# A change to a kernel

A Trainium2 kernel in raw Bass. Each change is traced through the code before it is run; then its result is given, and at the end why.

## The inputs

From the reference program:

~~~python
D_MODEL = 2048
BATCH = 1
SEQ = 256
DEPTH = 1
HEAD_DIM = 128
MIX_WIDTH = D_MODEL
A_HEADS = MIX_WIDTH // (2 * HEAD_DIM)
B_HEADS = MIX_WIDTH // (2 * HEAD_DIM)
A_WIDTH = A_HEADS * HEAD_DIM
B_WIDTH = B_HEADS * HEAD_DIM
DIFF_DIM = HEAD_DIM // 2
IN_WIDTH = 3 * A_WIDTH + 3 * B_WIDTH
DILATED_CONFIGS = ((128, 1), (512, 4), (2048, 16))
ROPE_THETA = 500000.0
ROPE_FRACTION = 4
D_FF = ((-(-8 * D_MODEL // 3) + 255) // 256) * 256
Q_BLOCK = 128
RMS_EPS = 1e-6
SUBLN_EPS = 1e-5
NEG_INF = -1e30
FOX_HEADS = 8
FOX_HD = 128
FOX_WIDTH = FOX_HEADS * FOX_HD
MLSTM_HEADS = 4
MLSTM_DQK = 128
MLSTM_DV = 256
MLSTM_QK_WIDTH = MLSTM_HEADS * MLSTM_DQK
MLSTM_V_WIDTH = MLSTM_HEADS * MLSTM_DV
MLSTM_CHUNK = 64
D_FF_2 = 5632
CONV_W = 3
EPS = 1e-6
OFF_FQ = 0
OFF_FK = OFF_FQ + FOX_WIDTH
OFF_FV = OFF_FK + FOX_WIDTH
OFF_FF = OFF_FV + FOX_WIDTH
OFF_MQ = OFF_FF + FOX_HEADS
OFF_MK = OFF_MQ + MLSTM_QK_WIDTH
OFF_MV = OFF_MK + MLSTM_QK_WIDTH
OFF_MO = OFF_MV + MLSTM_V_WIDTH
def setup_inputs(seed=0):
    out = dict(first_inputs(seed))
    for name, value in second_inputs(seed + 1).items():
        if name != "x":
            out[name + "_2"] = value
    return out
def setup_inputs(seed=0):
    import zlib
    import numpy as np
    out = dict(_drawn_inputs(seed))
    spreads = {}
    factors = {'lambda_qk': 8.0,
     'subln': 3.917,
     'norm_ffn': 3.302,
     'q_norm_g_2': 4.08,
     'k_norm_g_2': 3.201,
     'm_i_bias_2': 64.0,
     'conv_b_2': 4.135}
    for name, (base, spread) in spreads.items():
        noise = np.random.default_rng([zlib.crc32(name.encode()), seed]).standard_normal(out[name].shape)
        drawn = base * np.exp(spread * noise) if base else spread * noise
        out[name] = __import__('jax').numpy.asarray(drawn.astype(out[name].dtype))
    for name, factor in factors.items():
        out[name] = (out[name] * factor).astype(out[name].dtype)
    return out
~~~

## The kernel

This version passes the check below. Parts that the changes do not touch are left out, as marked.

~~~python
from contextlib import ExitStack
import math
import concourse.bass as bass
from concourse import mybir
F32 = mybir.dt.float32
F32R = mybir.dt.float32r
ALU = mybir.AluOpType
ACT = mybir.ActivationFunctionType
X = mybir.AxisListType.X
P = 128
D = 2048
S = 256
NT = S // P
KT = D // P
HEADS = 8
M_HEADS = 4
M_DV = 256
HALF = HEADS * P
FF = 5632
# ... lines 20 to 24 left out
UK = 2
W = 512
NS = 4
# ... lines 28 to 35 left out
NG = HEADS + 2 * M_HEADS
G_ATTN, G_FFN, G_FINAL, G_NORM1, G_NORM2 = (KT * j for j in range(5))
G_SUBLN, G_Q, G_K, G_M = 5 * KT, 5 * KT + 1, 5 * KT + 2, 5 * KT + 3
N_GAIN = G_M + 2 * M_HEADS
CONV_T = 2 * FF // P
def plan():
    phases, unit, by_act, by_dve = {}, 0, 0, 0
    def add(name, units, act, dve):
# ... lines 44 to 66 stand in the diff
HEAD_STEPS = (0, 1, 4, 5, 8)
LAST_DIL_STEPS = (1, 2, 4, 5, 7)
MLSTM_STEPS = (1, 3, 7, 8, 12)
FOX_M_STEPS, FOX_A_STEPS = (2, 3, 6, 7, 9), (2, 3, 5, 6, 7)
N_SPLIT = PH["out_b"][0] + NS
N_CONST = 5 + NS
N_SMALL = 21
X_BEHIND = (0, 2, 3)
START_BANKS = (4, 5, 6, 7, 2, 3, 4, 5)
FREE = 3
def at(i, c, step):
    return c if i is None else i * step + c
class Head:
    def __init__(self, i, first, per):
        self.i, self.first, self.per = i, first, per
    def num(self, scale=1, c=0):
# ... lines 83 to 91 left out
        self.qk_T = one("qk_T")
# ... lines 93 to 105 left out
        self.ms = one("ms")
        self.rstd = one("rstd")
# ... lines 108 to 111 left out
def two_blocks(nc, a, out):
    ctx = ExitStack()
    with ctx:
        def sb(name, shape, dt=F32):
            return ctx.enter_context(nc.sbuf_tensor(name, [P, *shape], dt))
        def sem(name):
            return ctx.enter_context(nc.semaphore(name))
        x = sb("x", [NT, D])
        xT_hi, xT_lo = sb("xT_hi", [KT * S], F32R), sb("xT_lo", [KT * S], F32R)
        yT_hi, yT_lo = sb("yT_hi", [KT * S], F32R), sb("yT_lo", [KT * S], F32R)
        raw = [sb(f"raw{j}", [UK, W]) for j in range(NS)]
        w_hi = [sb(f"w_hi{j}", [UK, W], F32R) for j in range(NS)]
        w_lo = [sb(f"w_lo{j}", [UK, W], F32R) for j in range(NS)]
        z1, z2 = sb("z1", [NT, C3]), sb("z2", [NT, C3])
        ident, tri, ones = sb("ident", [P]), sb("tri", [P]), sb("ones", [P])
# ... lines 127 to 132 left out
        conv = sb("conv", [4 * CONV_T])
# ... lines 134 to 141 left out
        prob = sb("prob", [NT * 2 * S])
# ... lines 143 to 145 left out
        junk = sb("junk", [W])
        neg_max, top = sb("neg_max", [NT, 2]), sb("top", [NT])
        den, rden = sb("den", [2, NT]), sb("rden", [2, NT])
        coef, floor = sb("coef", [NT]), sb("floor", [NT])
        head_ss, head_ms, head_rstd = sb("head_ss", [4]), sb("head_ms", [4]), sb("head_rstd", [4])
        eps_diff, eps_mlstm, eps_fox = (sb(n, [4]) for n in ("eps_diff", "eps_mlstm", "eps_fox"))
        part_ss = sb("part_ss", [NT, 4])
# ... lines 153 to 159 stand in the diff
        gates_T = y[0:NG, 0, :]
        h_norm = prob[:, 2 * S:4 * S].rearrange("p (t n) -> p t n", t=NT)
# ... lines 162 to 176 stand in the diff
        fresh = [z2f[:, 2 * D + g * NT * W:2 * D + (g + 1) * NT * W].rearrange("p (t n) -> p t n", t=NT) for g in range(2)]
        merged = z1f[:, 0:NT * D].rearrange("p (t n) -> p t n", t=NT)
        gm_buf = z1f[:, NT * D:NT * (D + W)].rearrange("p (t n) -> p t n", t=NT)
        ga_buf = [[z2[:, 0, 0:W], z2[:, 1, 0:W]], [z2[:, 0, HALF:HALF + W], z2[:, 0, 2 * HALF:2 * HALF + W]],
                  [z1f[:, NT * (D + W):][:, t * W:(t + 1) * W] for t in range(NT)], [gm_buf[:, t, :] for t in range(NT)]]
        conv_rows = z2f[0:CONV_T, 0:4 * P].rearrange("p (j c) -> p j c", j=4)
        lam_in = z2f[:, 4 * P:6 * P].rearrange("p (j c) -> p j c", j=4)
        lam_prod = z2f[:, 6 * P:7 * P].rearrange("p (j c) -> p j c", j=2)
        gain_rows = z2f[:, 7 * P:9 * P].rearrange("p (j c) -> p j c", j=2)
        sq_out0, sq_out1 = (v[:, D:3 * D].rearrange("p (t n) -> p t n", t=NT) for v in (z2f, z1f))
        raw_landed = [sem(f"raw_landed{j}") for j in range(NS)]
        hi_ready, lo_ready = sem("hi_ready"), sem("lo_ready")
        slot_used = sem("slot_used")
        by_act, by_dve = sem("evac_by_act"), sem("evac_by_dve")
        x_landed = [sem(f"x_landed{j}") for j in range(4)]
        rows_landed, ident_landed = sem("rows_landed"), sem("ident_landed")
        small_landed, gate_w_landed, final_landed = sem("small_landed"), sem("gate_w_landed"), sem("final_landed")
        const_set = sem("const_set")
        rows_T, gain_ready, gain_step = sem("rows_T"), sem("gain_ready"), sem("gain_step")
        kt_T, kt_hi, kt_lo = sem("kt_T"), sem("kt_hi"), sem("kt_lo")
        x_sq, part_sq, ss_ready = sem("x_sq"), sem("part_sq"), sem("ss_ready")
# ... lines 198 to 208 stand in the diff
        cum_done, cum_read, decay_ready = sem("cum_done"), sem("cum_read"), sem("decay_ready")
        diag_ready, decay_bc, den_part, floor_ready = sem("diag_ready"), sem("decay_bc"), sem("den_part"), sem("floor_ready")
        norm_step, gates_copied = sem("norm_step"), sem("gates_copied")
        x2_ready, warm = sem("x2_ready"), sem("warm")
        stored = sem("stored")
        hb = HeadSems(sem, "diff", ("masked", "raw_max"))
        ha = HeadSems(sem, "dil", ("raw_max", "coef", "mixed", "sq", "ms", "rstd"))
        hm = HeadSems(sem, "mlstm", ("rope",))
        hf = HeadSems(sem, "fox", ("rope", "row_max", "coef", "mixed"))
        block = ctx.enter_context(nc.Block())
        ds = bass.ds
        def rows(w, k0=0, k1=None):
            r = w[k0:w.shape[0] if k1 is None else k1].rearrange("(u k p) n -> u p k n", k=UK, p=P)
            return [r[j] for j in range(r.shape[0])]
        def nothing(u):
            pass
        def multiplied(name, i, units, step):
            return slot_used, at(i, NS + PH[name][0] + units, step)
        def evac_free(sem_, name, col, i, g):
            return sem_, at(i, FREE + PH[name][col] + 2 * g - 2, 4)
        BY_ACT, BY_DVE = 1, 2
        SUMMED = {base: PH[name][BY_DVE] for base, name in ((KT, "out_a"), (2 * KT, "ffn1_down2"), (4 * KT, "out2"))}
        CAUSAL_COLS = ((0, 0, P), (1, P, S))
        @block.sync
        def _(sp):
# ... lines 234 to 243 left out
            def heads_turn(name, i, c0, behind=None):
                cols = a["w_in"][0][:, c0:c0 + C3].rearrange("(u k p) (c n) -> u k p c n", k=UK, p=P, c=3)
                n = PH[name][0]
                for g in range(2):
                    for u in range(8):
                        src = [cols[u][k][:, :, ds(at(i, g * P, 2 * P), P)] for k in range(UK)]
# ... lines 250 to 256 left out
            def stream(name, loops, parts):
                step = sum(len(units) for units, _, _ in parts)
# ... lines 259 to 295 left out
            for i in range(2):
                for j in range(8):
                    n = PH["out_b"][0] + j
                    src, c = rows(w_out, HALF, D)[j % 4], (2 * i + j // 4) * W
# ... lines 300 to 310 left out
            def ffn(name, w_gate, w_up, up0, w_down):
                f0 = 0
                for t, width in enumerate(THIRDS):
                    stream(f"{name}_up{t}", width // W, [
                        (rows(w_gate), lambda i: i * W + f0, W), (rows(w_up), lambda i: i * W + (up0 + f0), W)])
                    pairs(f"{name}_down{t}", 2, rows(w_down, f0, f0 + width), 0, W)
                    f0 += width
# ... lines 318 to 328 left out
            for g in range(4):
                cols = slice(g * W, (g + 1) * W)
                sp.wait_ge(by_dve, FREE + PH["ffn2_down2"][BY_DVE] + 2 * g + 2)
# ... lines 332 to 334 left out
        def _(pe):
            def by_token(acc, src, kt, n, k, width, first, last):
                hi, lo = src
                for t in range(NT):
                    q = slice(kt * S + t * P, kt * S + (t + 1) * P)
                    o = acc[t][:, 0:width]
                    pe.matmul(o, hi[:, q], w_hi[n % NS][:, k, 0:width], start=first, stop=False)
# ... lines 342 to 357 stand in the diff
                    pe.wait_ge(*also)
                for u in range(units):
                    n = PH[name][0] + u0 + u
                    if ready:
                        ready(u)
# ... lines 363 to 372 stand in the diff
                return lambda u: pe.wait_ge(kt_lo, base + UK * (u + 1))
            def turn_qk(s, h):
                pe.wait_ge(s.staged, h.upto())
                if s is hm:
                    pe.wait_ge(hm.y_lo, h.num(2, FREE))
                for c in range(2):
                    for t in range(NT):
                        mm = pe.transpose(ps[4][:, c * S + t * P:c * S + (t + 1) * P], stage[:, t, c, :], ident[:])
                mm.then_inc(s.qk_T, 1)
            def turn_p(s, src, blocks):
                for j, c in enumerate(blocks):
                    mm = pe.transpose(ps[4][:, j * P:(j + 1) * P], src[:, c:c + P], ident[:])
                mm.then_inc(s.p_T, 1)
            def values(s, h, z, col, width, blocks):
# ... lines 387 to 389 left out
                for t in range(NT):
                    keys = [kt for kt in range(2) if (t, kt) in blocks]
                    for kt in keys:
                        j = blocks[t, kt]
                        mm = pe.matmul(ps[7][:, t * width:(t + 1) * width], pT[:, j * P:(j + 1) * P],
                                       z[:, kt, ds(col, width)], start=kt == keys[0], stop=kt == keys[-1])
                mm.then_inc(s.pv, 1)
            def turn_y(s, h, bank, c0, tiles):
                pe.wait_ge(s.y, h.upto(2))
                for e in range(tiles):
                    for t in range(NT):
                        c = c0 + e * S + t * P
                        mm = pe.transpose(bank[:, c:c + P], y[:, t, e * P:(e + 1) * P], ident[:])
# ... lines 403 to 407 left out
            def start_T(j):
                for c in range(2):
                    for t in range(NT):
                        kt = 2 * j + c
                        mm = pe.transpose(ps[START_BANKS[j]][:, c * S + t * P:c * S + (t + 1) * P], x[:, t, kt * P:(kt + 1) * P], ident[:])
# ... lines 413 to 484 left out
                def behind(u):
                    diff_head(u + 6, Head(i, -2, 2))
                    diff_head(u - 2, Head(i, -1, 2))
                    diff_head(u - 10, Head(i, 0, 2))
                heads_turn("in_b", i, behind)
            def behind(u):
                diff_head(u + 6, Head(0, 6, 0))
                diff_head(u - 2, Head(0, 7, 0))
                dil_head(u - 10, Head(0, 0, 0))
            heads_turn("in_a", 0, behind)
            with pe.Fori(1, 4) as i:
                def behind(u):
                    dil_head(u + 6, Head(i, -2, 2))
                    dil_head(u - 2, Head(i, -1, 2))
                    dil_head(u - 10, Head(i, 0, 2))
                heads_turn("in_a", i, behind)
            def behind(u):
                dil_head(u + 6, Head(0, 6, 0))
                dil_head(u, Head(0, 7, 0), LAST_DIL_STEPS)
# ... lines 504 to 547 left out
                    def up_turn(i, behind):
                        for g in range(2):
                            group(up, i, 16, g, 8, xT, 0, evac_free(by_dve, up, BY_DVE, i, g), ready=tiles_ready(KT), behind=behind)
                    def behind(u):
                        if u == 1 and t == 0:
                            turn_x(3, KT)
                    up_turn(0, behind)
                    with pe.Fori(1, n_fg) as i:
                        def behind(u):
                            if u == 1:
                                turn_act(up, fg0 - 1, i)
                        up_turn(i, behind)
                    def first(u):
                        if u == 1:
                            pe.wait_ge(by_dve, FREE + PH[down][BY_DVE])
                            turn_act(up, fg0 - 1, n_fg)
                    def act_ready(u):
                        pe.wait_ge(tok_lo, FREE + 2 * (fg0 + u // 2 + 1))
# ... lines 566 to 575 left out
            def behind(u):
                if u == 1:
                    turn_x(3, 2 * KT)
# ... lines 579 to 601 left out
            def behind(u):
                if u == 0:
                    gates()
                if u == 3:
                    gates_back()
                if u == 8:
                    cumulate()
# ... lines 609 to 611 left out
            with pe.Fori(0, 4) as i:
                h = Head(i, 0, 1)
                def behind(u):
# ... lines 615 to 622 left out
                    if u == u_scores:
                        pe.wait_ge(hm.qkT, h.upto(2))
                        for t, c, n in CAUSAL_COLS:
                            mm = pe.matmul(ps[6][:, c:c + n], qkT[:, 0, t * P:(t + 1) * P], qkT[:, 1, 0:n], start=True, stop=True)
# ... lines 627 to 636 left out
            def fox_head(u, h, at_units):
# ... lines 638 to 640 left out
                if u == u_scores:
                    pe.wait_ge(hf.qkT, h.upto(2))
                    pe.wait_ge(diag_ready, h.upto(2, 2 * M_HEADS + 2))
                    for t, c, n in CAUSAL_COLS:
                        pe.matmul(ps[6][:, c:c + n], qkT[:, 0, t * P:(t + 1) * P], qkT[:, 1, 0:n], start=True, stop=False)
                        for kt in range(t + 1):
                            mm = pe.matmul(ps[6][:, c + kt * P:c + (kt + 1) * P], ones[:], diag[:, kt, :],
# ... lines 648 to 656 left out
            pe.wait_ge(hm.y_lo, FREE + 2 * M_HEADS)
            with pe.Fori(0, 4) as i:
                def behind(u):
                    fox_head(u, Head(i, 0, 1), FOX_M_STEPS)
                group("gate_m", i, 12, 0, 8, xT, 0, (by_act, at(i, FREE + PH["gate_m"][BY_ACT] - 2, 2)), behind=behind,
                      also=(hf.y_lo, Head(i, 0, 1).num(1, FREE)))
                group("gate_m", i, 12, 1, 4, yT, HEADS, (by_dve, at(i, FREE + PH["gate_m"][BY_DVE], 2)), behind=behind, u0=8)
            pe.wait_ge(by_act, FREE + PH["gate_a"][BY_ACT])
            with pe.Fori(0, 2) as i:
                def behind(u):
                    for g in range(2):
                        fox_head(u - 8 * g, Head(i, M_HEADS + g, 2), FOX_A_STEPS)
                for g in range(2):
                    group("gate_a", i, 16, g, 8, xT, 0, evac_free(by_act, "gate_a", BY_ACT, i, g), behind=behind,
                          also=(by_dve, FREE + PH["gate_a"][BY_DVE]) if g else None)
            pe.wait_ge(by_act, FREE + PH["proj_a"][BY_ACT] - 2)
            merge = 3 * KT, (fresh_ready, 0)
# ... lines 674 to 707 stand in the diff
            def split(n, i, step, width=W):
                loads = UK if n < N_SPLIT else 1
                before = 0 if n < N_SPLIT else (UK - 1) * N_SPLIT // NS
                act.wait_ge(raw_landed[n % NS], at(i, 16 * (loads * (n // NS + 1) + before), 16 * loads * step // NS))
                act.wait_ge(slot_used, at(i, n + 1, step))
                nc.scalar.activation(w_hi[n % NS][:, :, 0:width], raw[n % NS][:, :, 0:width], ACT.Copy).then_inc(hi_ready, 1)
            def turn(name, i, units, behind=nothing, width=W, ahead=True):
                for u in range(units):
                    if ahead or u + NS < units:
                        split(PH[name][0] + NS + u, i, units, width if u + NS < units else W)
                    behind(u)
# ... lines 719 to 721 left out
            def start_tile(kt):
# ... lines 723 to 725 left out
                nc.scalar.activation(xT_hi[:, kt * S:(kt + 1) * S], ps[START_BANKS[kt // 2]][:, kt % 2 * S:(kt % 2 + 1) * S],
                                     ACT.Copy, scale=gain[:, G_ATTN + kt:G_ATTN + kt + 1]).then_inc(kt_hi, 1)
# ... lines 728 to 733 left out
            def evac(name, i, g, dst, col, width, scale, func=ACT.Copy, step=16):
                act.wait_ge(*multiplied(name, i, 8 * (g + 1), step))
                for t in range(NT):
                    o = dst[t] if isinstance(dst, list) else dst[:, t, ds(col, width)]
                    nc.scalar.activation(o, pair[g][t][:, 0:width], func,
                                         scale=scale[:, t:t + 1]).then_inc(by_act, 1)
# ... lines 740 to 746 left out
            def squares(s, h, width, scale):
                act.wait_ge(s.rden, h.upto())
                act.wait_ge(s.pv, h.upto())
                for t in range(NT):
                    nc.scalar.activation(junk[:, t * width:(t + 1) * width], ps[7][:, t * width:(t + 1) * width], ACT.Square,
                                         scale=scale[:, t:t + 1], accum_out=head_ss[:, t:t + 1]).then_inc(s.sq, 1)
# ... lines 753 to 806 left out
                def behind(u):
                    diff_head(u + 6, Head(i, -2, 2))
                    diff_head(u - 2, Head(i, -1, 2))
                    diff_head(u - 10, Head(i, 0, 2))
                    heads_out(u, "in_b", i, z1)
                turn("in_b", i, 16, behind, WH)
            act.wait_ge(gain_ready, 3)
            def behind(u):
                diff_head(u + 6, Head(0, 6, 0))
                diff_head(u - 2, Head(0, 7, 0))
                dil_head(u - 10, Head(0, 0, 0))
                heads_out(u, "in_a", 0, z2)
            turn("in_a", 0, 16, behind, WH)
            with act.Fori(1, 4) as i:
                def behind(u):
                    dil_head(u + 6, Head(i, -2, 2))
                    dil_head(u - 2, Head(i, -1, 2))
                    dil_head(u - 10, Head(i, 0, 2))
                    heads_out(u, "in_a", i, z2)
                turn("in_a", i, 16, behind, WH)
            def behind(u):
                dil_head(u + 6, Head(0, 6, 0))
                dil_head(u, Head(0, 7, 0), LAST_DIL_STEPS)
# ... lines 830 to 866 left out
                    def hi_part(fg, i):
                        act.wait_ge(tok_T, at(i, fg + 1, 1))
                        for b in range(2):
                            nc.scalar.activation(yT_hi[:, ds(at(i, (2 * b - 4) * S, 4 * S), 2 * S)], ps[4 + b][:], ACT.Copy).then_inc(tok_hi, 1)
                    def behind(u):
                        if u == 1 and t == 0:
                            x_hi(3, KT, xT_hi, G_FFN)
                        if u == 8:
                            gate_tanh(0)
                    turn(up, 0, 16, behind)
                    with act.Fori(1, n_fg) as i:
                        def behind(u):
                            if u == 2:
                                hi_part(fg0 - 1, i)
                            if u == 8:
                                gate_tanh(i)
                        turn(up, i, 16, behind)
                    def first(u):
                        if u == 2:
                            hi_part(fg0 - 1, n_fg)
# ... lines 887 to 933 left out
            with act.Fori(0, 4) as i:
                h = Head(i, 0, 1)
                def behind(u):
# ... lines 937 to 939 left out
                    if u == 4:
# ... lines 941 to 943 left out
                        for t in range(NT):
                            nc.scalar.activation(floor[:, t:t + 1], f_sum[:, t, ds(h.num(1, HEADS + M_HEADS), 1)], ACT.Exp, scale=-1.0,
                                                 bias=neg_max[:, 0, t:t + 1]).then_inc(floor_ready, 1)
# ... lines 947 to 975 left out
            with act.Fori(0, 4) as i:
                def behind(u):
                    fox_head(u, Head(i, 0, 1), FOX_M_STEPS)
                    if u == 7:
                        act.wait_ge(by_dve, at(i, FREE + PH["gate_m"][BY_DVE], 2))
                        evac("gate_m", i, 0, gm_buf, 0, W, half_rstd2, ACT.Tanh, 12)
                turn("gate_m", i, 12, behind)
            act.wait_ge(by_dve, FREE + PH["gate_a"][BY_DVE])
            for i in range(2):
                def behind(u):
                    for g in range(2):
                        fox_head(u - 8 * g, Head(i, M_HEADS + g, 2), FOX_A_STEPS)
                        if u == 8 * g + 7:
                            evac("gate_a", i, g, ga_buf[2 * i + g], 0, W, half_rstd2, ACT.Tanh)
                turn("gate_a", i, 16, behind)
            residual("proj_a", 4, 3 * KT, xT_hi, None)
            def behind(u):
                if u == 1:
                    x_hi(3, 3 * KT, xT_hi, None)
            residual("out2", 8, 4 * KT, yT_hi, G_NORM2, 2, also=behind)
            def ffn2():
# ... lines 997 to 1021 stand in the diff
                        own(u, 0)
# ... lines 1023 to 1035 stand in the diff
            ffn2()
        @block.vector
        def _(dve):
            v = nc.vector
            def f32(t):
                return t.bitcast(F32)
            def split(n, i, step, width=W):
# ... lines 1043 to 1051 stand in the diff
            dve.wait_ge(rows_T, 1)
            v.tensor_copy(gain[:, 0:KT], ps[0][:, 0:KT]).then_inc(gain_ready, 1)
            dve.wait_ge(gain_ready, 1)
            def start_tiles(u):
                for kt in (2 * u, 2 * u + 1):
                    dve.wait_ge(kt_hi, 2 * u + 2)
                    c = slice(kt * S, (kt + 1) * S)
                    v.scalar_tensor_tensor(xT_lo[:, c], ps[START_BANKS[kt // 2]][:, kt % 2 * S:(kt % 2 + 1) * S],
                                           gain[:, G_ATTN + kt:G_ATTN + kt + 1], f32(xT_hi[:, c]), ALU.mult, ALU.subtract).then_inc(kt_lo, 1)
            for u in range(NS):
                start_tiles(u)
                split(u, None, 0, WH)
            def parameters():
# ... lines 1065 to 1069 left out
                v.tensor_copy(conv[:], ps[5][:, 0:4 * CONV_T]).then_inc(gain_ready, 1)
# ... lines 1071 to 1144 left out
                def behind(u):
                    diff_head(u + 6, Head(i, -2, 2))
                    diff_head(u - 2, Head(i, -1, 2))
                    diff_head(u - 10, Head(i, 0, 2))
                turn("in_b", i, 16, behind, WH)
            def behind(u):
                diff_head(u + 6, Head(0, 6, 0))
                diff_head(u - 2, Head(0, 7, 0))
                dil_head(u - 10, Head(0, 0, 0))
            turn("in_a", 0, 16, behind, WH)
            with dve.Fori(1, 4) as i:
                def behind(u):
                    dil_head(u + 6, Head(i, -2, 2))
                    dil_head(u - 2, Head(i, -1, 2))
                    dil_head(u - 10, Head(i, 0, 2))
# ... lines 1160 to 1166 left out
                def behind(u):
                    if i == 0:
                        dil_head(u + 6, Head(0, 6, 0))
                        dil_head(u, Head(0, 7, 0), LAST_DIL_STEPS)
                    for g in range(2):
                        if u == 4 * g + 3:
                            add_in_place("out_b", i, g, 4)
# ... lines 1174 to 1231 left out
                    def behind(u):
                        if u == 1 and t == 0:
                            x_lo(3, KT, xT_hi, xT_lo, G_FFN)
                            sum_squares(0)
                        own(u, 0)
                    turn(up, 0, 16, behind)
                    with dve.Fori(1, n_fg) as i:
                        def behind(u):
                            if u == 2:
                                lo_part(fg0 - 1, i)
                            own(u, i)
                        turn(up, i, 16, behind)
                    def first(u):
                        if u == 2:
                            lo_part(fg0 - 1, n_fg)
                        if u == 0 and t == 0:
                            dve.wait_ge(x_kept, FREE + 4)
# ... lines 1249 to 1252 left out
                            def behind(u):
                                if i == 0:
                                    first(u)
                                for g in range(2):
                                    if u == (g + 1) * units - 1:
                                        add_in_place(down, i, g, units)
# ... lines 1259 to 1292 left out
            def behind(u):
                if u == 4:
                    gates_bias()
                if u == 6:
                    log_sigmoid()
                if u == 8:
                    decays()
# ... lines 1300 to 1370 left out
            with dve.Fori(0, 4) as i:
                def behind(u):
                    fox_head(u, Head(i, 0, 1), FOX_M_STEPS)
                    if u == 11:
                        dve.wait_ge(*multiplied("gate_m", i, 12, 12))
                        dve.wait_ge(by_act, at(i, FREE + PH["gate_m"][BY_ACT] + 2, 2))
                        for t in range(NT):
                            v.scalar_tensor_tensor(merged[:, t, ds(i * W, W)], gm_buf[:, t, :], 1.0, pair[1][t][:], ALU.add, ALU.mult).then_inc(by_dve, 1)
                turn("gate_m", i, 12, behind)
            with dve.Fori(0, 2) as i:
                def behind(u):
                    for g in range(2):
                        fox_head(u - 8 * g, Head(i, M_HEADS + g, 2), FOX_A_STEPS)
                turn("gate_a", i, 16, behind)
            def merge_a(q):
                i, g = q // 2, q % 2
                dve.wait_ge(by_act, FREE + PH["gate_a"][BY_ACT] + 2 * q + 2)
                dve.wait_ge(*multiplied("proj_a", i, 4 * (g + 1), 8))
                for t in range(NT):
                    v.scalar_tensor_tensor(fresh[g][:, t, :], ga_buf[q][t], 1.0, pair[g][t][:], ALU.add, ALU.mult).then_inc(by_dve, 1)
                for t in range(NT):
                    dve.wait_ge(by_dve, FREE + PH["proj_a"][BY_DVE] + 2 * q + t + 1)
                    v.tensor_tensor(fresh[g][:, t, :], fresh[g][:, t, :], merged[:, t, q * W:(q + 1) * W], ALU.add).then_inc(fresh_ready, 1)
            residual("proj_a", 4, 3 * KT, xT_hi, xT_lo, None, merge_a)
            def behind(u):
# ... lines 1396 to 1481 stand in the diff
                        turn(down, i, 2 * units, behind, ahead=t < 2 or i == 0)
                    fg0 += n_fg
            ffn2()
        @block.gpsimd
        def _(pool):
            g_ = nc.gpsimd
            g_.memset(ones[:], 1.0).then_inc(const_set, 1)
            g_.memset(minus_half[:], -0.5).then_inc(const_set, 1)
            for dst, eps in ((eps_diff, P * SUBLN_EPS), (eps_mlstm, M_DV * RMS_EPS), (eps_fox, P * RMS_EPS)):
                g_.memset(dst[:], eps).then_inc(const_set, 1)
            for j in range(NS):
# ... lines 1493 to 1499 stand in the diff
            def factor(n, dst):
                g_.tensor_scalar(ms[:], ss[:], 1.0 / D, RMS_EPS, ALU.mult, ALU.add).then_inc(ms_ready, 1)
                pool.wait_ge(ms_ready, n)
                return g_.tensor_tensor(dst[:], ms[:], minus_half[:, 0:NT], ALU.pow)
            pool.wait_ge(x_sq, 2)
            factor(1, rstd).then_inc(rstd_ready, 1)
            def rope_head(s, h, phase, z, table, heads4, rot):
                half = rot // 2
                pool.wait_ge(by_act, h.num(2, FREE + PH[phase][BY_ACT] + 2))
                pool.wait_ge(s.qk_T, h.num(1, FREE))
                g_.tensor_copy(stage[:].rearrange("p t c n -> p t (c n)"), z[:, :, ds(h.num(WH), 2 * P)]).then_inc(s.rope, 1)
# ... lines 1511 to 1515 left out
                g_.tensor_tensor(w[:, :, 0:half], r[:, :, half:rot], table[:, 1, :, 0:half], ALU.mult).then_inc(s.rope, 1)
                g_.tensor_tensor(w[:, :, half:rot], r[:, :, 0:half], table[:, 1, :, half:rot], ALU.mult).then_inc(s.rope, 1)
# ... lines 1518 to 1591 left out
        both = [np.concatenate([c, c], 1), np.concatenate([-s, s], 1)]
# ... lines 1593 to 1615 left out
~~~

## The check

Each version is built for the chip and then run in the instruction-level simulator with its race detector on. The run must end, and the outputs must be finite and agree with the reference within bounds. A version can fail by a data race, a semaphore race, a deadlock, NaN or inf, wrong values, a read of memory that it has not written, or a refusal by the build. The simulator fills memory that was never written with NaN and refuses most reads of bytes that still belong to an earlier tile.

## Change 1, to the kernel above

~~~diff
--- before.py
+++ after.py
@@ -44,23 +44,23 @@
         nonlocal unit, by_act, by_dve
         phases[name] = (unit, by_act, by_dve)
         unit, by_act, by_dve = unit + units, by_act + act, by_dve + dve
-    def ffn(name):
+    def ffn(name, by):
         for t, width in enumerate(THIRDS):
             n = width // W
-            add(f"{name}_up{t}", 16 * n, 0, 4 * n)
+            add(f"{name}_up{t}", 16 * n, 4 * n if by == "act" else 0, 4 * n if by == "dve" else 0)
             add(f"{name}_down{t}", 4 * (width // (UK * P)), 0, 8)
     add("in_b", 64, 16, 0)
     add("in_a", 64, 16, 0)
     add("out_b", 16, 0, 8)
     add("out_a", 16, 0, 8)
-    ffn("ffn1")
+    ffn("ffn1", "dve")
     add("in_m", 48, 12, 0)
     add("in_f", 64, 16, 0)
     add("gate_m", 48, 8, 8)
     add("gate_a", 32, 8, 0)
     add("proj_a", 16, 0, 8)
     add("out2", 32, 0, 8)
-    ffn("ffn2")
+    ffn("ffn2", "act")
     add("end", 0, 0, 0)
     return phases
 PH = plan()
@@ -153,7 +153,6 @@
         ss, ms = sb("ss", [NT]), sb("ms", [NT])
         rstd, rstd_n, rstd2, half_rstd2 = sb("rstd", [NT]), sb("rstd_n", [NT]), sb("rstd2", [NT]), sb("half_rstd2", [NT])
         half_r, half_r_sq = sb("half_r", [NT]), sb("half_r_sq", [NT])
-        r_bc = prob[:, 0:S]
         diag = sb("diag", [NT, P])
         gz, lf, f_sum = sb("gz", [NT, NG]), sb("lf", [NT, NG]), sb("f_sum", [NT, NG])
         gt, a_gate = sb("gt", [NT, NG]), sb("a_gate", [NT, M_HEADS])
@@ -162,15 +161,13 @@
         ps = [ctx.enter_context(nc.psum_tensor(f"ps{j}", [P, W], F32)) for j in range(8)]
         pair = (ps[0:2], ps[2:4])
         z1f, z2f = (z[:, :, :].rearrange("p t n -> p (t n)") for z in (z1, z2))
-        PAD = 2
         def tiles4(v, n):
             return v.rearrange("p (f s) -> p f s", f=4, s=n)
-        gate_u = tiles4(z1f[:, 0:4 * (S + PAD)], S + PAD)
-        up_u = tiles4(z1f[:, 4 * (S + PAD):8 * (S + PAD)], S + PAD)
-        gate_z = tiles4(z1f[:, 8 * (S + PAD):8 * (S + PAD) + 4 * S], S)
+        gate_z = tiles4(z1f[:, 2 * NT * W:3 * NT * W], S)
         up_z = tiles4(z2f[:, 0:4 * S], S)
         tanh_z = tiles4(z2f[:, 4 * S:8 * S], S)
-        tok_gate = z1f[:, 8 * (S + PAD):8 * (S + PAD) + NT * W].rearrange("p (t n) -> p t n", t=NT)
+        tok_gate = z1f[:, 2 * NT * W:3 * NT * W].rearrange("p (t n) -> p t n", t=NT)
+        tok_u = [z1f[:, g * NT * W:(g + 1) * NT * W].rearrange("p (t n) -> p t n", t=NT) for g in range(2)]
         tok_act = z2f[:, 0:NT * W].rearrange("p (t n) -> p t n", t=NT)
         tok_tanh = z2f[:, NT * W:2 * NT * W].rearrange("p (t n) -> p t n", t=NT)
         gain_final_bc = z2f[:, 8 * S:8 * S + D]
@@ -198,11 +195,11 @@
         ms_ready, rstd_ready, norm1_step = sem("ms_ready"), sem("rstd_ready"), sem("norm1_step")
         x_kept, fresh_ready = sem("x_kept"), sem("fresh_ready")
         lam_step, lam_exp, lam_ready = sem("lam_step"), sem("lam_exp"), sem("lam_ready")
-        r_diag, r_bc_T, r_bc_ready = sem("r_diag"), sem("r_bc_T"), sem("r_bc_ready")
+        tok_u_T = [sem("tok_gate_T"), sem("tok_up_T")]
         ffn_scale, tok_tanh_ready, tok_T, tok_hi, tok_lo = (sem(n) for n in (
             "ffn_scale", "tok_tanh_ready", "tok_T", "tok_hi", "tok_lo"))
         tanh_ready, silu_step, act_hi, act_lo = sem("tanh_ready"), sem("silu_step"), sem("act_hi"), sem("act_lo")
-        conv_start, conv_step, pad_set = sem("conv_start"), sem("conv_step"), sem("pad_set")
+        conv_start, conv_step = sem("conv_start"), sem("conv_step")
         gate_hi, gate_lo = sem("gate_hi"), sem("gate_lo")
         gates_done, gates_evac, gates_step, gates_act, log_f = (sem(n) for n in (
             "gates_done", "gates_evac", "gates_step", "gates_act", "log_f"))
@@ -342,16 +339,7 @@
                     pe.matmul(o, hi[:, q], w_lo[n % NS][:, k, 0:width], start=False, stop=False)
                     mm = pe.matmul(o, lo[:, q], w_hi[n % NS][:, k, 0:width], start=False, stop=last)
                 return mm
-            def by_feature(acc, src, kt, n, k, first, last):
-                hi, lo = (v[:, kt * S:(kt + 1) * S] for v in src)
-                for f in range(4):
-                    c = slice(f * P, (f + 1) * P)
-                    o = acc[f // 2][:, (f % 2) * S:(f % 2 + 1) * S]
-                    pe.matmul(o, w_hi[n % NS][:, k, c], hi, start=first and f % 2 == 0, stop=False)
-                    pe.matmul(o, w_hi[n % NS][:, k, c], lo, start=False, stop=False)
-                    mm = pe.matmul(o, w_lo[n % NS][:, k, c], hi, start=False, stop=last and f % 2 == 1)
-                return mm
-            def group(name, i, step, g, units, src, kt0, free, width=W, feature=False, ready=None, behind=nothing, u0=None, also=None):
+            def group(name, i, step, g, units, src, kt0, free, width=W, ready=None, behind=nothing, u0=None, also=None):
                 u0 = g * units if u0 is None else u0
                 pe.wait_ge(*free)
                 if also:
@@ -363,10 +351,7 @@
                     pe.wait_ge(lo_ready, at(i, NS + n + 1, step))
                     for k in range(UK):
                         j = u * UK + k
-                        if feature:
-                            mm = by_feature(pair[g], src, kt0 + j, n, k, j == 0, j == units * UK - 1)
-                        else:
-                            mm = by_token(pair[g], src, kt0 + j, n, k, width, j == 0, j == units * UK - 1)
+                        mm = by_token(pair[g], src, kt0 + j, n, k, width, j == 0, j == units * UK - 1)
                     mm.then_inc(slot_used, 1)
                     behind(u0 + u)
             def tiles_ready(base):
@@ -674,34 +659,44 @@
             residual("proj_a", 4, yT, 0, *merge, ready=lambda u: pe.wait_ge(hf.y_lo, FREE + UK * (u + 1)),
                      also=(by_act, FREE + PH["proj_a"][BY_ACT]))
             residual("out2", 8, xT, 0, 4 * KT, last=merge, ready=tiles_ready(3 * KT))
-            def broadcast_rstd():
-                pe.wait_ge(r_diag, 2)
-                for t in range(NT):
-                    mm = pe.matmul(ps[4][:, t * P:(t + 1) * P], ones[:], diag[:, t, :], start=True, stop=True)
-                mm.then_inc(r_bc_T, 1)
+            def turn_u(g, fg, i):
+                pe.wait_ge(by_act, at(i, FREE + PH["ffn2_up0"][BY_ACT] + 4 * fg + 2 * g + 2, 4))
+                pe.wait_ge(act_lo, at(i, FREE + 4 * fg, 4))
+                for f in range(4):
+                    for t in range(NT):
+                        mm = pe.transpose(ps[4 + 2 * g + f // 2][:, f % 2 * S + t * P:f % 2 * S + (t + 1) * P],
+                                          tok_u[g][:, t, f * P:(f + 1) * P], ident[:])
+                mm.then_inc(tok_u_T[g], 1)
             def ffn2():
                 fg0 = 0
                 for t, width in enumerate(THIRDS):
                     up, down, n_fg, units = f"ffn2_up{t}", f"ffn2_down{t}", width // W, width // (UK * P)
-                    def up_turn(i, behind=nothing):
+                    def up_turn(i, behind):
                         for g in range(2):
-                            group(up, i, 16, g, 8, yT, 0, evac_free(by_dve, up, BY_DVE, i, g), feature=True,
-                                  ready=tiles_ready(4 * KT), behind=behind)
+                            group(up, i, 16, g, 8, yT, 0, evac_free(by_act, up, BY_ACT, i, g), ready=tiles_ready(4 * KT), behind=behind)
                     def behind(u):
-                        if u == 1:
+                        if u == 1 and t == 0:
                             turn_x(3, 4 * KT)
-                        if u == 4:
-                            broadcast_rstd()
-                    if t == 0:
-                        up_turn(0, behind)
-                    with pe.Fori(1 if t == 0 else 0, n_fg) as i:
-                        up_turn(i)
-                    def act_ready(u, f=fg0):
-                        pe.wait_ge(act_lo, f + u // 2 + 1)
+                        if u == 8:
+                            turn_u(0, fg0, 0)
+                    up_turn(0, behind)
+                    with pe.Fori(1, n_fg) as i:
+                        def behind(u):
+                            if u == 0:
+                                turn_u(1, fg0 - 1, i)
+                            if u == 8:
+                                turn_u(0, fg0, i)
+                        up_turn(i, behind)
+                    def first(u):
+                        if u == 0:
+                            turn_u(1, fg0 + n_fg - 1, 0)
+                    def act_ready(u):
+                        pe.wait_ge(act_lo, FREE + 4 * fg0 + UK * (u + 1))
+                    for i in range(2):
+                        for g in range(2):
+                            group(down, i, 2 * units, g, units, xT, 0, evac_free(by_dve, down, BY_DVE, i, g), ready=act_ready,
+                                  behind=first if i == 0 else nothing)
                     fg0 += n_fg
-                    with pe.Fori(0, 2) as i:
-                        for g in range(2):
-                            group(down, i, 2 * units, g, units, xT, 0, evac_free(by_dve, down, BY_DVE, i, g), ready=act_ready)
             ffn2()
         @block.scalar
         def _(act):
@@ -997,25 +992,36 @@
                 fg0 = 0
                 for t, width in enumerate(THIRDS):
                     up, down, n_fg, units = f"ffn2_up{t}", f"ffn2_down{t}", width // W, width // (UK * P)
+                    def scaled(i, g):
+                        act.wait_ge(rstd_ready, 5)
+                        evac(up, i, g, tok_u[g], 0, W, rstd)
+                    def first_tap(i, g, z):
+                        act.wait_ge(tok_u_T[g], at(i, fg0 + 1, 1))
+                        for f in range(4):
+                            col = at(i, 4 * fg0 + f + g * (CONV_T // 2), 4)
+                            nc.scalar.activation(z[:, f, :], ps[4 + 2 * g + f // 2][:, f % 2 * S:(f % 2 + 1) * S], ACT.Identity,
+                                                 scale=conv[:, ds(col + 2 * CONV_T, 1)], bias=conv[:, ds(col + 3 * CONV_T, 1)]).then_inc(conv_start, 1)
                     def gate_tanh(i):
                         act.wait_ge(conv_step, at(i, 16 * fg0 + 8, 16))
                         nc.scalar.activation(tanh_z, gate_z, ACT.Tanh, scale=0.5).then_inc(tanh_ready, 1)
-                    def first_tap(i, g, u, z):
-                        act.wait_ge(by_dve, at(i, FREE + PH[up][BY_DVE] + 2 * g + 2, 4))
-                        for f in range(4):
-                            col = at(i, 4 * fg0 + f + g * (CONV_T // 2), 4)
-                            nc.scalar.activation(z[:, f, :], u[:, f, PAD:PAD + S], ACT.Identity, scale=conv[:, ds(col + 2 * CONV_T, 1)],
-                                                 bias=conv[:, ds(col + 3 * CONV_T, 1)]).then_inc(conv_start, 1)
-                    def hi_part(i):
-                        act.wait_ge(silu_step, at(i, 2 * (fg0 + 1), 2))
-                        nc.scalar.activation(tiles4(xT_hi[:, ds(at(i, 0, 4 * S), 4 * S)], S), up_z, ACT.Copy, scale=0.5).then_inc(act_hi, 1)
+                    def hi_part(i, half):
+                        for f in (2 * half, 2 * half + 1):
+                            act.wait_ge(silu_step, at(i, 5 * fg0 + 2 + f, 5))
+                            nc.scalar.activation(xT_hi[:, ds(at(i, f * S, 4 * S), S)], up_z[:, f, :], ACT.Copy, scale=0.5).then_inc(act_hi, 1)
                     def own(u, i):
                         if u == 7:
-                            first_tap(i, 0, gate_u, gate_z)
-                        if u == 10:
+                            scaled(i, 0)
+                        if u == 9:
+                            first_tap(i, 0, gate_z)
+                        if u == 11:
                             gate_tanh(i)
                         if u == 15:
-                            first_tap(i, 1, up_u, up_z)
+                            scaled(i, 1)
+                    def late(u, i):
+                        if u == 1:
+                            first_tap(i, 1, up_z)
+                        if u in (2, 3):
+                            hi_part(i, u - 2)
                     def behind(u):
                         if u == 1 and t == 0:
                             x_hi(3, 4 * KT, yT_hi, G_NORM2)
@@ -1023,13 +1029,11 @@
                     turn(up, 0, 16, behind)
                     with act.Fori(1, n_fg) as i:
                         def behind(u):
-                            if u == 0:
-                                hi_part(i - 1)
+                            late(u, i - 1)
                             own(u, i)
                         turn(up, i, 16, behind)
                     def behind(u):
-                        if u == 0:
-                            hi_part(n_fg - 1)
+                        late(u, n_fg - 1)
                     for i in range(2):
                         turn(down, i, 2 * units, behind if i == 0 else nothing, ahead=t < 2 or i == 0)
                     fg0 += n_fg
@@ -1043,9 +1047,8 @@
                 dve.wait_ge(hi_ready, at(i, n + 1, step))
                 v.tensor_tensor(w_lo[n % NS][:, :, 0:width], raw[n % NS][:, :, 0:width], f32(w_hi[n % NS][:, :, 0:width]),
                                 ALU.subtract).then_inc(lo_ready, 1)
-            def turn(name, i, units, behind=nothing, width=W, ahead=True, before=nothing):
+            def turn(name, i, units, behind=nothing, width=W, ahead=True):
                 for u in range(units):
-                    before(u)
                     if ahead or u + NS < units:
                         split(PH[name][0] + NS + u, i, units, width if u + NS < units else W)
                     behind(u)
@@ -1396,86 +1399,71 @@
                 if u == 1:
                     x_lo(3, 3 * KT, xT_hi, xT_lo, None)
             residual("out2", 8, 4 * KT, yT_hi, yT_lo, G_NORM2, lambda q: add_fresh("out2", q, 8, 2), also=behind)
-            for u in (gate_u, up_u):
-                v.memset(u[:, :, 0:PAD], 0.0).then_inc(pad_set, 1)
-            dve.wait_ge(pad_set, 2)
             def ffn2():
-                r_both = r_bc.unsqueeze(1).to_broadcast([P, 2, S])
-                def rstd_diag():
-                    dve.wait_ge(rstd_ready, 5)
-                    for t in range(NT):
-                        v.tensor_scalar(diag[:, t, :], ident[:], rstd[:, t:t + 1], None, ALU.mult).then_inc(r_diag, 1)
-                def copy_r():
-                    dve.wait_ge(r_bc_T, 1)
-                    v.tensor_copy(r_bc, ps[4][:, 0:S]).then_inc(r_bc_ready, 1)
-                    dve.wait_ge(r_bc_ready, 1)
                 fg0 = 0
                 for t, width in enumerate(THIRDS):
                     up, down, n_fg, units = f"ffn2_up{t}", f"ffn2_down{t}", width // W, width // (UK * P)
-                    def scaled(i, g, dst):
-                        dve.wait_ge(*multiplied(up, i, 8 * (g + 1), 16))
-                        for b in range(2):
-                            v.tensor_tensor(dst[:, 2 * b:2 * b + 2, PAD:PAD + S], pair[g][b][:].rearrange("p (f s) -> p f s", f=2), r_both,
-                                            ALU.mult).then_inc(by_dve, 1)
-                    def convolve(i, g, u, z, j):
-                        tap = 2 - j
-                        for f in range(4):
-                            if j == 1:
-                                dve.wait_ge(conv_start, at(i, 8 * fg0 + 4 * g + f + 1, 8))
-                            else:
-                                dve.wait_ge(conv_step, at(i, 16 * fg0 + 8 * g + f + 1, 16))
-                            w = conv[:, ds(at(i, 4 * fg0 + f + g * (CONV_T // 2) + tap * CONV_T, 4), 1)]
-                            v.scalar_tensor_tensor(z[:, f, :], u[:, f, tap:tap + S], w, z[:, f, :], ALU.mult, ALU.add).then_inc(conv_step, 1)
+                    def tap(i, g, z, f, j, after):
+                        dve.wait_ge(*after)
+                        w = conv[:, ds(at(i, 4 * fg0 + f + g * (CONV_T // 2) + (2 - j) * CONV_T, 4), 1)]
+                        c0 = f % 2 * S
+                        v.scalar_tensor_tensor(z[:, f, j:S], ps[4 + 2 * g + f // 2][:, c0:c0 + S - j], w, z[:, f, j:S],
+                                               ALU.mult, ALU.add).then_inc(conv_step, 1)
+                    def started(i, g, f):
+                        return conv_start, at(i, 8 * fg0 + 4 * g + f + 1, 8)
+                    def stepped(i, n):
+                        return conv_step, at(i, 16 * fg0 + n, 16)
                     def silu(i):
                         dve.wait_ge(tanh_ready, at(i, fg0 + 1, 1))
                         v.scalar_tensor_tensor(gate_z, tanh_z, 1.0, gate_z, ALU.add, ALU.mult).then_inc(silu_step, 1)
-                        dve.wait_ge(silu_step, at(i, 2 * fg0 + 1, 2))
-                    def act_lo_part(i):
-                        dve.wait_ge(act_hi, at(i, fg0 + 1, 1))
-                        c = ds(at(i, 0, 4 * S), 4 * S)
-                        v.scalar_tensor_tensor(tiles4(xT_lo[:, c], S), up_z, 0.5, tiles4(f32(xT_hi[:, c]), S), ALU.mult, ALU.subtract).then_inc(act_lo, 1)
-                    def product(i):
-                        dve.wait_ge(conv_step, at(i, 16 * fg0 + 16, 16))
-                        v.tensor_tensor(up_z, up_z, gate_z, ALU.mult).then_inc(silu_step, 1)
-                    def before(u, i):
-                        if u == 15:
-                            scaled(i, 1, up_u)
+                    def up_half(i, half):
+                        fs = (2 * half, 2 * half + 1)
+                        done = 8 + 4 * half
+                        for f in fs:
+                            tap(i, 1, up_z, f, 1, started(i, 1, f))
+                        for f in fs:
+                            tap(i, 1, up_z, f, 2, stepped(i, done + f % 2 + 1))
+                        dve.wait_ge(silu_step, at(i, 5 * fg0 + 1, 5))
+                        for f in fs:
+                            dve.wait_ge(*stepped(i, done + 2 + f % 2 + 1))
+                            v.tensor_tensor(up_z[:, f, :], up_z[:, f, :], gate_z[:, f, :], ALU.mult).then_inc(silu_step, 1)
+                    def act_lo_part(i, half):
+                        for f in (2 * half, 2 * half + 1):
+                            dve.wait_ge(act_hi, at(i, 4 * fg0 + f + 1, 4))
+                            c = ds(at(i, f * S, 4 * S), S)
+                            v.scalar_tensor_tensor(xT_lo[:, c], up_z[:, f, :], 0.5, f32(xT_hi[:, c]), ALU.mult, ALU.subtract).then_inc(act_lo, 1)
                     def own(u, i):
-                        if u == 7:
-                            scaled(i, 0, gate_u)
-                        if u == 8:
-                            convolve(i, 0, gate_u, gate_z, 1)
                         if u == 9:
-                            convolve(i, 0, gate_u, gate_z, 2)
+                            for f in range(4):
+                                tap(i, 0, gate_z, f, 1, started(i, 0, f))
+                        if u == 10:
+                            for f in range(4):
+                                tap(i, 0, gate_z, f, 2, stepped(i, f + 1))
                         if u == 12:
                             silu(i)
-                        if u == 15:
-                            convolve(i, 1, up_u, up_z, 1)
-                            convolve(i, 1, up_u, up_z, 2)
-                            product(i)
+                    def late(u, i):
+                        if u in (1, 2):
+                            up_half(i, u - 1)
+                        if u in (2, 3):
+                            act_lo_part(i, u - 2)
                     def behind(u):
                         if t == 0:
                             if u == 1:
                                 x_lo(3, 4 * KT, yT_hi, yT_lo, G_NORM2)
                                 sum_squares(2)
-                            if u == 3:
-                                rstd_diag()
-                            if u == 5:
-                                copy_r()
                         own(u, 0)
-                    turn(up, 0, 16, behind, before=lambda u: before(u, 0))
+                    turn(up, 0, 16, behind)
                     with dve.Fori(1, n_fg) as i:
                         def behind(u):
-                            if u == 0:
-                                act_lo_part(i - 1)
+                            late(u, i - 1)
                             own(u, i)
-                        turn(up, i, 16, behind, before=lambda u: before(u, i))
+                        turn(up, i, 16, behind)
                     for i in range(2):
                         def behind(u):
-                            if u == 0 and i == 0:
-                                act_lo_part(n_fg - 1)
-                                if t == 0:
-                                    dve.wait_ge(x_kept, FREE + 12)
+                            if i == 0:
+                                late(u, n_fg - 1)
+                            if u == 0 and i == 0 and t == 0:
+                                dve.wait_ge(x_kept, FREE + 12)
                             for g in range(2):
                                 if u == (g + 1) * units - 1:
                                     add_in_place(down, i, g, units)
@@ -1493,7 +1481,7 @@
                 g_.memset(raw[j][:, :, WH:W], 0.0).then_inc(const_set, 1)
             pool.sem_inc(lo_ready, NS)
             pool.sem_inc(slot_used, NS)
-            for s in (by_act, by_dve, tok_lo, part_sq, x_kept, *(h.qk_T for h in (hb, ha, hm, hf)), *(h.ms for h in (hb, hm, hf)),
+            for s in (by_act, by_dve, tok_lo, act_lo, part_sq, x_kept, *(h.qk_T for h in (hb, ha, hm, hf)), *(h.ms for h in (hb, hm, hf)),
                       *(h.y_lo for h in (hb, ha, hm, hf))):
                 pool.sem_inc(s, FREE)
             pool.wait_ge(const_set, N_CONST)
~~~

### Trace

1. Hunks in order.
- `plan`: ffn2 up phases count 4 per group on `by_act`, none on `by_dve`.
- `r_bc`, `PAD`, `gate_u`, `up_u` removed. `gate_z` and `tok_gate` move to z1f 2048:3072; new `tok_u[g]` at z1f 0:1024 and 1024:2048.
- Semaphores `r_diag`, `r_bc_T`, `r_bc_ready`, `pad_set` removed; `tok_u_T[0..1]` added.
- PE: `by_feature` and `broadcast_rstd` removed. `turn_u` transposes `tok_u[g]` into `ps[4+2g]`, `ps[5+2g]`. Up groups wait on `by_act`; `act_ready` recounted.
- ACT: `scaled` evacuates `pair[g]`; `first_tap` reads PSUM; `hi_part` runs per tile.
- DVE: `tap` reads PSUM; product and `act_lo_part` run per tile.
- Pool: `act_lo` starts at FREE = 3.

2. Counts. FF/W = 11 groups. `THIRDS` is left out; 4, 4, 3 is used only as an example. Let B = `PH["ffn2_up0"][BY_ACT]` and G the global group number.
- `by_act`: `evac` adds 2 per call and down phases add 0, so `scaled(G, g)` ends at 3+B+4G+2g+2. `turn_u` waits for that number; `turn_u(1, fg0 - 1, i)` gives group fg0+i−1.
- `conv_step`, group 0: gate j=1 gives 1..4, j=2 gives 5..8; `gate_tanh` waits 8. Up half 0 gives 9, 10, then 11, 12, with `stepped` waits 9, 10 and 11, 12. Half 1 gives 13..16 with `done` = 12. Group 10 ends at 176.
- `silu_step`: silu gives 5G+1, products 5G+2..5G+5; `hi_part` waits `5 * fg0 + 2 + f`.
- `act_hi` and `act_lo`: 4 per group. Down unit u uses tiles 2u, 2u+1 and waits 3+4·fg0+2(u+1).
Past the initial offsets each counter has one producing engine, and every waited value is reached.

3. Can the three streams lock? PE at up unit 8 needs `scaled(i, 0)`, issued at ACT u=7 behind the multiply of unit 7, already issued. It also needs `act_lo` of group G−1, finished at DVE u=3, whose split of unit 7 needs only unit 3 multiplied. `turn_u(1, ...)` after unit 0 needs ACT u=15 of the turn before. In the down phase `first` fires at u=0 of i=0, g=0 only, since g=1 starts at `u0 = units`. With three groups, unit 4 needs DVE u=2 and unit 5 needs DVE u=3; those splits need units 2 and 3 multiplied. No cycle forms.

4. Values. `by_token` leaves tokens on partitions, so `scale=rstd[:, t:t+1]` is the factor the removed broadcast supplied; the `rstd_ready` wait of 5 moved to ACT with it. The old `u[:, f, tap:tap + S]` with two pad columns shifted tap 1 by one token and tap 0 by two. The new `z[:, f, j:S]` against `c0:c0 + S - j` with weight column `(2 - j) * CONV_T` is the same shift. Columns 0..j−1 receive nothing, which equals the zero pad. The arithmetic is unchanged.

5. Legality and first writes. `tap` has one PSUM tensor input, one SBUF input and an SBUF pointer scalar. The transposes are fp32, 128 columns each; two f × two t fill a bank's 512 columns before `tok_u_T` rises. `tok_u[g]` is written whole (t = 0, 1, width W) by `scaled` before `turn_u` reads it. No SBUF or PSUM tensor is added.

6. Reuse of SBUF buffers.
- `tok_u[g]` rewritten for G+1: ACT has waited on `tok_u_T[g]` of G in `first_tap`.
- `gate_z` rewritten at ACT u=9: `hi_part` at u=3 waited for the last product that reads it.
- `up_z` rewritten by `first_tap(i, 1, up_z)`: its transposes waited `act_lo` ≥ 3+4G, covering all reads of group G−1.
- `tanh_z` rewritten at u=11: the same `silu_step` waits cover silu.
All four are closed by a semaphore chain.

7. PE writes into banks 4–7. `turn_u(0)` for G waits `act_lo` ≥ 3+4G. That follows products of G−1, which follow silu, which follows `conv_step` 8, so every gate tap and `first_tap` read is complete. `turn_u(1)` for G likewise follows the up taps of G−1. For G=0 the unit matmuls have waited `tiles_ready(4 * KT)` to the last tile. Which banks `turn_x` uses is left out.

8. Banks 0–3 at phase changes. Down g=0 and g=1 wait only on `by_dve`, but PE has already waited on `by_act` in `turn_u(0)` and `turn_u(1)` of the last group, which covers ACT's reads of both pairs. The other direction is weaker. `up1`, i=0, g=0 now waits only `by_act`, while DVE's `add_in_place(down0, 1, 0)` last read `pair[0]`. With 8 units that add is at DVE u=7, and the split PE waits for through `lo_ready` is at u=12. The Trainium skill's "PSUM — Partial Sum Buffer" calls the VectorE queue strict FIFO, so the later increment probably covers the read. The body of `add_in_place` is left out. This stays a possible fault, first met at the phase changes.

9. ACT and DVE on one bank. In `first_tap` ACT reads `ps[4 + 2 * g + f // 2][:, f % 2 * S:(f % 2 + 1) * S]` and raises `conv_start` by 1 per f. For G=0, g=0:
- f=0: bank 4, columns 0:256, count 1.
- f=1: bank 4, columns 256:512, count 2.
- f=2: bank 5, columns 0:256, count 3.
- f=3: bank 5, columns 256:512, count 4.
DVE's `tap(i, 0, gate_z, 0, 1, started(i, 0, 0))` waits `conv_start` ≥ 1 and reads bank 4, columns 0:255, on all 128 partitions. Does anything else hold it behind ACT's f=1 read? DVE's earlier wait at u=9 is `hi_ready` for unit 13, which ACT raises in `split` before `first_tap`, so it does not. ACT's f=1 waits on nothing from DVE. The two reads of bank 4 are unordered. Tap f=2 waits 3 and is unordered with ACT's f=3 on bank 5. In `up_half`, f=0 waits 5 against ACT's read that yields 6 on bank 6, and f=2 waits 7 against 8 on bank 7. This recurs for all 11 groups.

10. Is a read beside a read a fault? The same skill page states that any two engines on one bank × quadrant collide, a ScalarE read with a VectorE read included and at disjoint columns too, with wrong data for the readers; its rule is to guard by bank, not by address. The unchanged `start_tiles` does that: `dve.wait_ge(kt_hi, 2 * u + 2)` holds both DVE reads until both ACT reads of the bank are done. The old convolution read `gate_u` and `up_u` in SBUF, where a per-tile wait was enough. The move to PSUM kept the per-tile wait, and the guard by bank is missing.

11. Weighing. Counts, progress, values and operand legality hold. The unguarded ACT/DVE pair on bank 4 has no ordering edge whatever the schedule and is met at unit 9 of the first ffn2 up turn. It ranks above the possible `pair` reuse of step 8. The remaining doubt is whether the detector reports a collision of two reads when they happen not to overlap in time; if it does not, the version would likely pass. The forecast is a data race, reported as a PSUM bank conflict between `first_tap` f=1 and `tap` f=0.

Verdict before the run: it fails with a data race (chance of passing: 24 in 100).

### Result

The version failed with a data race.

~~~text
PsumBankConflict: PSUM bank conflict (core 0): DVE READ(ps4) and the earlier Activation READ(ps4) both use PSUM bank 4, partitions 0-31, and nothing orders them: the earlier instruction is Activation instruction #1170 and engine DVE is only synchronized with Activation instructions through #1169.
Prior Instruction I-15307 : ACT Activation out=[dt.float32@z1_set+2304:[[6144, 128], [1, 256]]] in=[dt.float32@ps4_set+256:[[512, 128], [1, 256]], dt.float32@conv_set+265:[[352, 128], [1, 1]], dt.float32@conv_set+177:[[352, 128], [1, 1]], 0] func=ActivationFunctionType.Identity  update:S[conv_start]++1
Current Instruction I-18665 : DVE TensorScalarPtr wait:S[conv_start]>=1 out=[dt.float32@z1_set+2049:[[6144, 128], [1, 255]]] in=[dt.float32@ps4_set:[[512, 128], [1, 255]], dt.float32@conv_set+88:[[352, 128], [1, 1]], dt.float32@z1_set+2049:[[6144, 128], [1, 255]]] op0=AluOpType.mult reverse0=False op1=AluOpType.add reverse1=False apply_transpose=False is_tensor_scalar_addr=False is_scalar_tensor_tensor=True is_tensor_tensor_scan=False negate_second_output=False  update:S[conv_step]++1
~~~

## Trying a fix

Step 9 found this fault: `conv_start` ≥ 1 releases DVE's `tap` on `ps4` after Activation instruction #1169 (f=0), while #1170, the f=1 read at `ps4_set+256`, is unordered. `started` must wait for both reads of the bank: 2, 2, 4, 4 and 6, 6, 8, 8.

~~~diff
--- before.py
+++ after.py
@@ -1411,5 +1411,5 @@
                                                ALU.mult, ALU.add).then_inc(conv_step, 1)
                     def started(i, g, f):
-                        return conv_start, at(i, 8 * fg0 + 4 * g + f + 1, 8)
+                        return conv_start, at(i, 8 * fg0 + 4 * g + 2 * (f // 2) + 2, 8)
                     def stepped(i, n):
                         return conv_step, at(i, 16 * fg0 + n, 16)
~~~

Each first tap now follows both Activation reads of its bank, for banks 4 to 7 in every group; second taps follow in DVE order. ACT's four reads wait on nothing from DVE between them, and the highest count, 8 per group, is still produced, so no deadlock arises. The next reads in those banks follow `act_lo` and `tok_u_T`. What remains is a fault hidden behind this one, such as the `pair` reuse of step 8 or left-out lines. Chance of passing: 82 in 100.

The patched version passed the check.

The run confirms that four waits raised by one per group, for f=0 and f=2 of each g, clear the report with no deadlock; the patched version was not run on a chip. It cures the fault, and on banks 4, 5 and 6 it rules out the overlap of the DVE tap with ACT's second read of the bank. The cause's "must wait" is too strong for bank 7: a `hi_ready` wait already ordered that tap, so its raise from 7 to 8 is redundant.

## Why change 1 failed

The rule that decides the case is in the Trainium skill's "PSUM — Partial Sum Buffer": two engines on one bank × quadrant collide, reads against reads and disjoint columns included. Before the change the taps read `gate_u` and `up_u` in SBUF, where a wait per tile sufficed.

On a chip, an overlap in time raises `PSUM_COLLISION` (status 1004) and readers mostly get wrong data; not run.

The trace in hindsight. One clause of step 9 is false: it counts the up tap f=2 on bank 7 (wait 7 against 8) among the unordered pairs. That tap runs in `up_half` at DVE u=2, behind a `split` whose `hi_ready` wait covers ACT's split at u=2, which ACT issues after all four reads of `first_tap(i, 1, up_z)` at u=1. The pairs on banks 4, 5 and 6 are unordered as stated. Steps 9 and 10 decided the case. The message settles the doubt of step 11: the detector reports two unordered reads of one bank. The possible fault of step 8, reuse of `pair[0]` after `add_in_place`, was not borne out: the patch leaves that code as it was, and the run with the race detector on reported nothing there. Steps 2, 3 and 8 rested on example values for the left-out `THIRDS`, step 7 on the left-out `turn_x`, and step 8 on the left-out body of `add_in_place`.

To carry over. When a change makes two engines access PSUM, map each tile to its bank and check that every access of one engine to a bank × quadrant is ordered before or after every access of the other to it, reads at other columns included. Any chain of waits may give that order, as `hi_ready` does on bank 7.
